# A change to a kernel

A Trainium2 kernel in Tile. Each change is traced through the code before it is run; then its result is given, and at the end why.

## The inputs

From the reference program:

~~~python
D_MODEL = 2048
BATCH = 1
SEQ = 512
DEPTH = 1
CHUNK = 64
Q_BLOCK = 128
SB_HEAD_DIM = 64
SB_WIDTH = D_MODEL // 2
SB_HEADS = SB_WIDTH // SB_HEAD_DIM
CONV_GROUP_DIM = 64
CONV_WIDTH = D_MODEL // 4
CONV_GROUPS = CONV_WIDTH // CONV_GROUP_DIM
CONV_KERNEL = 31
SG_HEAD_DIM = 128
SG_WIDTH = D_MODEL // 4
SG_HEADS = SG_WIDTH // SG_HEAD_DIM
SG_CHUNK = 128
D_MIX = SB_WIDTH + CONV_WIDTH + SG_WIDTH
D_IN_PROJ = 3 * SB_WIDTH + 2 * CONV_WIDTH + 2 * SG_WIDTH
D_FF = ((8 * D_MODEL // 3 + 255) // 256) * 256
FFN_CONV_KERNEL = 3
EPS = 1e-6
kernel_name = 'hybrid_sb_conformer_sgmlp_block'
_first_inputs = setup_inputs
_narrow_inputs = setup_inputs
~~~

The reference program's inputs, by name, type and shape:

~~~text
x: float32 [1, 512, 2048]
mix_norm: float32 [1, 2048]
w_in: float32 [1, 2048, 5120]
conv_w: float32 [1, 31, 512]
conv_b: float32 [1, 512]
conv_ln_g: float32 [1, 512]
conv_ln_b: float32 [1, 512]
sg_v_norm: float32 [1, 512]
sg_w: float32 [1, 4, 128, 128]
sg_b: float32 [1, 4, 128]
merge_norm: float32 [1, 2048]
w_out: float32 [1, 2048, 2048]
ffn_norm: float32 [1, 2048]
w_gate: float32 [1, 2048, 5632]
w_up: float32 [1, 2048, 5632]
ffn_conv_w: float32 [1, 3, 5632]
ffn_conv_b: float32 [1, 5632]
w_down: float32 [1, 5632, 2048]
final_norm: float32 [2048]
~~~

## The kernel

This version passes the check below. Parts that the changes do not touch are left out, as marked.

~~~python
import math
from contextlib import ExitStack
import concourse.bass as bass
import concourse.tile as tile
from concourse import mybir
from concourse.masks import make_identity
from concourse._compat import with_exitstack
F32 = mybir.dt.float32
F32R = mybir.dt.float32r
AF = mybir.ActivationFunctionType
ALU = mybir.AluOpType
P = 128
S = 512
D = 2048
KT = D // P
NT = S // P
DFF = 5632
NF = DFF // P
SBW = 1024
O_K, O_V, O_CV, O_SG = 1024, 2048, 3072, 4096
CVW = 512
SGW = 512
TAPS = 31
EPS = 1e-6
GELU_C = math.sqrt(2.0 / math.pi)
class Issue:
    RATE = {"scalar": (0.2, 0.00083), "vector": (0.12, 0.00104), "gpsimd": (0.15, 0.0012)}
    OPS = {
# ... lines 29 to 36 stand in the diff
        self.seq = 0
        self.scalar = _Engine(self, nc.scalar, "scalar")
        self.vector = _Engine(self, nc.vector, "vector")
        self.gpsimd = _Engine(self, nc.gpsimd, "gpsimd")
    def spawn(self, gen, delay=0.0):
        self.seq += 1
        self.tasks.append([self.now + delay, self.seq, gen])
    def _step(self, t):
        self.now = t[0]
        try:
            d = next(t[2])
            t[0] = self.now + max(d, 0.05)
        except StopIteration:
            self.tasks.remove(t)
        self.now = self.clock
    def pe(self, us):
        self.clock += us
        self.now = self.now + us
    def tick(self):
        self.now = self.clock
        while self.tasks:
            t = min(self.tasks, key=lambda t: (t[0], t[1]))
            if t[0] > self.clock:
                return
            self._step(t)
    def need(self, cond):
        while not cond():
            t = min(self.tasks, key=lambda t: (t[0], t[1]))
            self.clock = max(self.clock, t[0])
            self._step(t)
class _Engine:
    def __init__(self, issue, eng, name):
        self.issue, self.eng, self.name = issue, eng, name
    def __getattr__(self, op):
        f = getattr(self.eng, op)
        def call(*a, **k):
            out = k["out"] if "out" in k else a[0]
            n = 1
            for d in out.shape[1:]:
                n *= d
            fix, per = Issue.RATE[self.name]
# ... lines 78 to 84 stand in the diff
def trunk_kernel(
    ctx: ExitStack,
    tc: tile.TileContext,
    x, mix_norm, w_in, conv_w, conv_b, conv_ln_g, conv_ln_b, sg_v_norm, sg_w, sg_b,
    merge_norm, w_out, ffn_norm, w_gate, w_up, ffn_conv_w, ffn_conv_b, w_down, final_norm,
    out,
):
# ... lines 92 to 98 stand in the diff
    wp = ctx.enter_context(tc.tile_pool(name="wp", bufs=3))
    sb = ctx.enter_context(tc.tile_pool(name="sb", bufs=1))
    psum = ctx.enter_context(tc.tile_pool(name="psum", bufs=1, space=bass.MemoryType.PSUM))
    NS2K = 39
    def s2k(name, dt=F32):
        return sb.tile([P, S], dt, tag="s2k", bufs=NS2K, name=name)
    def mm(name):
        return psum.tile([P, S], F32, tag="mm", bufs=4, name=name)
    def zz(name):
        return psum.tile([P, S], F32, tag="zz", bufs=4, name=name)
    def act_tile(name):
        return act.tile([P, S], F32R, tag="act", name=name)
    def matmul(o, lhsT, rhs, start, stop, f32=False):
        n = 1
        for d in rhs.shape[1:]:
            n *= d
        iss.pe(max(0.00042 * n * (4 if f32 else 1), 0.43 if f32 else 0.109))
        return nc.tensor.matmul(o, lhsT=lhsT, rhs=rhs, start=start, stop=stop, skip_group_check=True)
# ... lines 117 to 153 stand in the diff
    pool.memset(neghalf, -0.5)
    eps_t = const.tile([P, 1], F32, name="eps_t")
    pool.memset(eps_t, EPS)
    def wcols(src, c0, n=KT):
        return [(src, 4 * q, 4, c0, 256) for q in range(n // 4)]
    SB_KT = list(range(8))
    OUT_ORDER = list(range(8, 12)) + SB_KT[:6] + list(range(12, 16)) + SB_KT[6:]
    plan = []
    for half in range(2):
        plan += wcols(w_in, O_CV + 256 * half) + wcols(w_in, O_CV + CVW + 256 * half)
    for g in range(4):
        for o in (O_V, 0, O_K):
            plan += wcols(w_in, o + 256 * g)
    for i in range(4):
        plan += wcols(w_in, O_SG + 256 * i)
    for nb in range(4):
        plan += [(w_out, OUT_ORDER[2 * i], 2, nb * S, S) for i in range(KT // 2)]
    def down_plan(g, nb):
        return [(w_down, 4 * g + 2 * i, 2, nb * S, S) for i in range(2)]
    NG = NF // 4
    for g in range(NG):
        for half in range(2):
            plan += wcols(w_gate, (4 * g + 2 * half) * P)
            plan += down_plan(g - 1, 2 * half) if g else []
            plan += wcols(w_up, (4 * g + 2 * half) * P)
# ... lines 179 to 185 stand in the diff
            src, k0, nk, c0, ncol = plan[i]
            raws[i] = wp.tile([P, nk, ncol], F32, tag="raw", bufs=3, name="w_raw")
            nc.sync.dma_start(
                out=raws[i],
                in_=src[k0 * P : (k0 + nk) * P, c0 : c0 + ncol].rearrange("(k p) c -> p k c", p=P),
            )
    def split(hi, lo, src, hi_eng=None, lo_eng=None):
        if hi_eng is None:
            act_.copy(hi, src)
# ... lines 195 to 249 stand in the diff
    def rstd_wide(out_, ms):
        act_.activation(out_, ms, AF.Ln, bias=eps_t)
        yield act_.activation(out_, out_, AF.Exp, scale=-0.5)
        t = s2k("newton")
        yield pool.tensor_tensor(out=t, in0=out_, in1=out_, op=ALU.mult)
        yield vec.scalar_tensor_tensor(out=t, in0=ms, scalar=EPS, in1=t, op0=ALU.add, op1=ALU.mult)
        pool.tensor_scalar(out=t, in0=t, scalar1=-0.5, scalar2=1.5, op0=ALU.mult, op1=ALU.add)
# ... lines 257 to 273 stand in the diff
        def add(tt, b, src):
            act_.activation(s2k("junk"), src, AF.Square, accum_out=ssq[:, tt, b : b + 1])
        def finish_(tt):
            acc = ssq[:, tt, :]
            pool.tensor_tensor(out=acc[:, 0:2], in0=acc[:, 0:2], in1=acc[:, 2:4], op=ALU.add)
            pool.tensor_tensor(out=acc[:, 0:1], in0=acc[:, 0:1], in1=acc[:, 1:2], op=ALU.add)
            rstd_cols(rs[:, tt : tt + 1], acc[:, 0:1], D)
        return rs, add, finish_
    def token_row(rs, name):
        ps = zz("ps_row")
        for tt in range(NT):
            dg = sb.tile([P, P], F32, tag="diag", bufs=2, name="diag")
            pool.tensor_scalar_mul(dg, ident, rs[:, tt : tt + 1])
            matmul(ps[:, tt * P : (tt + 1) * P], ones_f, dg, True, True, f32=True)
        r = const.tile([P, S], F32, name=f"row_{name}")
        vec.tensor_copy(r, ps)
        return r
    def load_transposed(parts_, b, tag_fn, g0):
        res = []
        for c in range(4):
            ps = tag_fn("ps_tr")
            for tt in range(NT):
                transpose(ps[:, tt * P : (tt + 1) * P], parts_[tt][:, c * P : (c + 1) * P], ident)
            hi, lo = act_tile("hT_hi"), act_tile("hT_lo")
            g = gcol(g0 + 4 * b + c)
            act_.activation(hi, ps, AF.Copy, scale=g)
            vec.scalar_tensor_tensor(
                out=lo, in0=ps, scalar=g, in1=hi.bitcast(F32), op0=ALU.mult, op1=ALU.subtract
# ... lines 302 to 322 stand in the diff
        out=tri_f, in_=tri_f, pattern=[[-1, P]], base=0, channel_multiplier=1,
        compare_op=ALU.is_ge, fill=0.0,
    )
    tri = const.tile([P, P], F32R, name="tri")
    pool_copy(tri, tri_f)
    mask_f = s2k("mask_f")[:, 0 : 3 * P]
    pool.memset(mask_f, 0.0)
    nc.gpsimd.affine_select(
        out=mask_f[:, 0 : 2 * P].rearrange("p (n c) -> p n c", n=2),
        in_=mask_f[:, 0 : 2 * P].rearrange("p (n c) -> p n c", n=2),
        pattern=[[0, 2], [1, P]], base=0, channel_multiplier=-1, compare_op=ALU.is_gt, fill=-1e30,
    )
    mask = const.tile([P, 3 * P], F32R, name="mask")
    pool_copy(mask, mask_f)
    ident_r = const.tile([P, P], F32R, name="ident_r")
    pool_copy(ident_r, ident)
    negones = const.tile([P, P], F32R, name="negones")
    pool.tensor_scalar(out=negones, in0=ones_f, scalar1=-1.0, scalar2=None, op0=ALU.mult)
    rstd1, add1, fin1 = token_stats("x")
    row1 = [None]
    def stats_x():
        for tt in range(NT):
            for b in range(4):
                add1(tt, b, xblk[b][tt])
                yield 0.7
            fin1(tt)
        yield 2.0
# ... lines 350 to 371 stand in the diff
        yield vec.tensor_scalar(
            out=acc, in0=h, scalar1=tap(TAPS - 1), scalar2=gcol(48 + ct), op0=ALU.mult, op1=ALU.add
        )
        for k in range(TAPS - 2, -1, -1):
            sh = TAPS - 1 - k
# ... lines 377 to 417 stand in the diff
            vf = sb.tile([P, 256], F32, tag="vf", bufs=2, name="vf")
            src = banks[tt // 2][:, (tt % 2) * 256 : (tt % 2) * 256 + 256]
            act_.activation(vf, src, AF.Copy, scale=rstd1[:, tt : tt + 1])
            v = sb.tile([P, 4, 2, 64], F32R, tag="v", bufs=8, name="v")
            vfr = vf.rearrange("p (h d) -> p h d", h=4)
            act_.copy(v[:, :, 0, :], vfr)
            vec.tensor_tensor(out=v[:, :, 1, :], in0=vfr, in1=v[:, :, 0, :].bitcast(F32), op=ALU.subtract)
# ... lines 425 to 458 stand in the diff
        pass
    def scores(hd, bank):
        z = zz("z_" + bank)
        hd.z[bank] = z
        for n, (j, c, t0) in enumerate(SEGS[bank]):
            ks = slice(j * P, (j + 1) * P)
            o = z[:, c : c + S - t0]
            matmul(o, hd.k[0][:, ks], hd.q[:, t0:S], n == 0, False)
            matmul(o, hd.k[1][:, ks], hd.q[:, t0:S], False, False)
        c = REAL[bank].start
        matmul(z[:, c : c + 256], ident_r, mask[:, 0:256] if bank == "C" else mask[:, 128:384], False, False)
    def bank_chain(hd, bank):
        scores(hd, bank)
        z, segs, real = hd.z[bank], SEGS[bank], REAL[bank]
        yield 0.2
        e = s2k("e")
        act_.activation(e[:, real], z[:, real], AF.Abs)
        act_.activation(e[:, real], e[:, real], AF.Exp, scale=-1.0)
        yield act_.activation(e[:, real], e[:, real], AF.Ln, bias=1.0)
        yield vec.scalar_tensor_tensor(
            out=e[:, real], in0=z[:, real], scalar=0.0, in1=e[:, real], op0=ALU.max, op1=ALU.add
        )
        sh, sl = s2k("sp_hi", F32R), s2k("sp_lo", F32R)
        if bank == "C":
            pool.memset(sh[:, 0:P].bitcast(F32), 0.0)
            pool.memset(sl[:, 0:P].bitcast(F32), 0.0)
        yield act_.copy(sh[:, real], e[:, real])
        yield vec.tensor_tensor(out=sl[:, real], in0=e[:, real], in1=sh[:, real].bitcast(F32), op=ALU.subtract)
        while (bank == "B" and "C" not in hd.sp) or (bank == "A" and "B" not in hd.sp):
            yield 0.3
        for part in (sh, sl):
            for j, c, t0 in segs:
                w = S - t0
                matmul(z[:, c : c + w], tri, part[:, c : c + w], False, False)
        for pi in range(2):
            if bank == "C":
                offs = ((256, 256, (sh, sl)[pi], 0),)
            else:
                c3 = {"B": 128, "A": 256}[bank]
                offs = ((c3, 256, hd.sp["C"][pi], 0), (c3, 256, hd.sp["C"][pi], 256))
                if bank == "A":
                    offs += ((128, 384, hd.sp["B"][pi], 0),)
            for c, w, src, sc in offs:
                matmul(z[:, c : c + w], negones, src[:, sc : sc + w], False, False)
        hd.sp[bank] = (sh, sl)
        yield 0.2
        wt = s2k("w")
        hd.exps += 1
        yield act_.activation(wt[:, real], z[:, real], AF.Exp)
        wh, wl = s2k("wt_hi", F32R), s2k("wt_lo", F32R)
        if bank == "C":
            pool.memset(wh[:, 0:P].bitcast(F32), 0.0)
            pool.memset(wl[:, 0:P].bitcast(F32), 0.0)
        yield split(wh[:, real], wl[:, real], wt[:, real], hi_eng=vec)
        if bank == "C":
            hd.av = zz("av")
        for pi, part in enumerate((wh, wl)):
            for n, (j, c, t0) in enumerate(segs):
                matmul(
                    hd.av[:, t0:S], hd.v[j][:, hd.h % 4].rearrange("p a d -> p (a d)"), part[:, c : c + S - t0],
                    bank == "C" and n == 0 and pi == 0, False,
                )
        hd.done += 1
    ypairs = {}
    def merge_av(hd):
        while hd.done < 3:
            yield 0.3
        if hd.h % 2 == 0:
            ypairs[hd.h // 2] = s2k("ypair")
        y = ypairs[hd.h // 2]
        a, b = HALF[hd.h % 2]
        yield 0.2
        yield act_.copy(y[a, :], hd.av[b, :])
# ... lines 532 to 542 stand in the diff
            for i, bank in enumerate("CBA"):
                iss.spawn(bank_chain(hd, bank), 1.4 * i)
            iss.spawn(merge_av(hd), 1.0)
            while hd.exps < 3:
                yield 0.3
            yield 0.6
# ... lines 549 to 558 stand in the diff
    def gate_weights():
        yield 6.0
        ps = zz("ps_ws")
        for h in range(4):
            transpose(ps[:, h * P : (h + 1) * P], wraw[:, h * P : (h + 1) * P], ident)
        yield 0.2
# ... lines 565 to 587 stand in the diff
        mx = zz("mixed")
        for n in range(NT):
            matmul(
                mx[:, n * P : (n + 1) * P], vn[n][:, h * P : (h + 1) * P], wst[:, h, :], True, True, f32=True
            )
        yield 0.2
        Y = s2k("sg_y")
        yield vec.scalar_tensor_tensor(
            out=Y.rearrange("p (n i) -> p n i", n=NT), in0=mx.rearrange("p (n i) -> p n i", n=NT),
# ... lines 597 to 620 stand in the diff
        hi, lo = act_tile("yT_hi"), act_tile("yT_lo")
        split(hi, lo, Yn[kt])
        yT[kt] = (hi, lo)
    rstd2, add2, fin2 = token_stats("x1")
    x1 = [[None] * NT for _ in range(4)]
    for kt in OUT_ORDER[:4]:
        out_operand(kt)
# ... lines 628 to 647 stand in the diff
        for tt in range(NT):
            vec.tensor_tensor(out=x1[nb][tt], in0=x1[nb][tt], in1=banks[tt], op=ALU.add)
            add2(tt, nb, x1[nb][tt])
    hT2 = []
    with tc.issue_after(end.ins):
        for nb in range(4):
            hT2 += load_transposed(x1[nb], nb, mm if nb % 2 == 0 else zz, 32)
    for tt in range(NT):
        fin2(tt)
# ... lines 657 to 671 stand in the diff
        return cols_f[k // 2][:, (k % 2) * NF + f : (k % 2) * NF + f + 1]
    prev = None
    for g in range(NG):
        cur = []
        for half in range(2):
            f0 = 4 * g + 2 * half
            gate = proj_t(hT2)
            sil = []
            for m in range(2):
                f = f0 + m
                gs = s2k("ff_g")
                vec.tensor_tensor(out=gs, in0=gate[m], in1=row2, op=ALU.mult)
                c = s2k("ff_c")
                act_.activation(c, gs, AF.Identity, bias=fcol(3, f), scale=fcol(2, f))
                for k in (1, 0):
                    sh = 2 - k
                    vec.scalar_tensor_tensor(
                        out=c[:, sh:S], in0=gs[:, 0 : S - sh], scalar=fcol(k, f), in1=c[:, sh:S],
                        op0=ALU.mult, op1=ALU.add,
                    )
                act_.activation(c, c, AF.Silu)
                sil.append(c)
            if prev is not None:
                down(prev, 2 * half)
            up = proj_t(hT2)
            for m in range(2):
                t = s2k("ff_t")
                vec.tensor_tensor(out=t, in0=up[m], in1=row2, op=ALU.mult)
                pool.tensor_tensor(out=t, in0=t, in1=sil[m], op=ALU.mult)
                th, tl = s2k("t_hi", F32R), s2k("t_lo", F32R)
                split(th, tl, t)
                cur.append((th, tl))
            if prev is not None:
                down(prev, 2 * half + 1)
        prev = cur
    for nb in range(4):
        down(prev, nb)
    fin = [s2k("fin") for _ in range(4)]
    for nb in range(4):
        nc.sync.dma_start(out=fin[nb], in_=final_norm[nb * S : (nb + 1) * S].partition_broadcast(P))
    rstd3, add3, fin3 = token_stats("o")
    for tt in range(NT):
        for nb in range(4):
            add3(tt, nb, x1[nb][tt])
        fin3(tt)
    for tt in range(NT):
        for nb in range(4):
            o = x1[nb][tt]
            vec.scalar_tensor_tensor(
                out=o, in0=o, scalar=rstd3[:, tt : tt + 1], in1=fin[nb], op0=ALU.mult, op1=ALU.mult
            )
            nc.sync.dma_start(out=out[tt * P : (tt + 1) * P, nb * S : (nb + 1) * S], in_=o)
_INS = ['x', 'mix_norm', 'w_in', 'conv_w', 'conv_b', 'conv_ln_g', 'conv_ln_b', 'sg_v_norm', 'sg_w', 'sg_b',
        'merge_norm', 'w_out', 'ffn_norm', 'w_gate', 'w_up', 'ffn_conv_w', 'ffn_conv_b', 'w_down', 'final_norm']
_OUTS = [((1, 512, 2048), 'float32')]
def kernel(**inputs):
# ... lines 728 to 730 left out
    from concourse import mybir as _mybir
    from concourse.bass_utils import run_bass_kernel_spmd as _run
    nc = _bacc.Bacc("TRN2", target_bir_lowering=False, num_devices=1)
    arrays, args = {}, []
    for name in _INS:
        a = _np.ascontiguousarray(inputs[name])
        arrays[f"in_{name}_dram"] = a
        args.append(nc.dram_tensor(f"in_{name}_dram", a.shape, _mybir.dt.from_np(a.dtype), kind="ExternalInput").ap())
    for i, (shape, dtype) in enumerate(_OUTS):
        dt = _mybir.dt.from_np(_np.dtype(dtype))
        args.append(nc.dram_tensor(f"out_{i}_dram", shape, dt, kind="ExternalOutput").ap())
# ... lines 742 to 746 left out
~~~

## The check

Each version is built for the chip and then run in the instruction-level simulator with its race detector on. The run must end, and the outputs must be finite and agree with the reference within bounds. A version can fail by a data race, a semaphore race, a deadlock, NaN or inf, wrong values, a read of memory that it has not written, or a refusal by the build. The simulator fills memory that was never written with NaN and refuses most reads of bytes that still belong to an earlier tile. Tile gives a tile its slot at its first write; tiles of one tag take their slots in the order in which the code first writes them, while other ready work may be reordered; a deadlock over slots is found when the kernel is built. The race detector takes semaphore waits and drains, with what follows from them, as order. Queue order serves between TensorE's matmuls and transposes, except in the row-tile case below; on another engine it does not order a compute instruction's write after an earlier compute instruction's read, whatever the distance. It also counts as data races, when nothing orders them, two engines on one PSUM bank and 32-partition quadrant, reads included; two matmuls from different row tiles of one tiling mode into one bank and quadrant; and two Pool instructions in which different Q7 cores both read or both write the same 16 partitions, the cores being counted from each operand's start partition. A wait on an engine's compute instruction covers its earlier compute instructions. Most reads of SBUF or PSUM bytes last written under another tensor's name are refused, padding included.

## Change 1, to the kernel above

~~~diff
--- before.py
+++ after.py
@@ -29,8 +29,9 @@
         ("vector", "tensor_copy"): 0.00052, ("vector", "reciprocal"): 0.0064,
         ("gpsimd", "tensor_tensor"): 0.0024, ("scalar", "copy"): 0.00083,
     }
-    def __init__(self, nc):
-        self.nc = nc
+    def __init__(self, tc):
+        nc = tc.nc
+        self.tc = tc
         self.now = self.clock = 0.0
         self.free = {"scalar": 0.0, "vector": 0.0, "gpsimd": 0.0}
         self.tasks = []
@@ -78,7 +79,9 @@
             per = Issue.OPS.get((self.name, op), per)
             i = self.issue
             i.free[self.name] = max(i.free[self.name], i.now) + fix + per * n
-            f(*a, **k)
+            ins = f(*a, **k)
+            if self.name == "scalar":
+                i.tc.keep_in_program_order(ins)
             return i.free[self.name] - i.now + 0.1
         return call
 @with_exitstack
@@ -92,7 +95,7 @@
     nc = tc.nc
     x, out = x[0], out[0]
     w_in, w_out, w_gate, w_up, w_down = w_in[0], w_out[0], w_gate[0], w_up[0], w_down[0]
-    iss = Issue(nc)
+    iss = Issue(tc)
     act_, vec, pool = iss.scalar, iss.vector, iss.gpsimd
     const = ctx.enter_context(tc.tile_pool(name="const", bufs=1))
     act = ctx.enter_context(tc.tile_pool(name="act", bufs=32))
@@ -117,37 +120,23 @@
     def transpose(o, in_, identity):
         iss.pe(0.107)
         nc.tensor.transpose(out=o, in_=in_, identity=identity)
-    nc.scalar.preload_act_table_set("natural_log_exp_and_others")
+    def exp_ln_table():
+        iss.free["scalar"] = max(iss.free["scalar"], iss.now) + 2.6
+        tc.keep_in_program_order(nc.scalar.preload_act_table_set("natural_log_exp_and_others"))
+    exp_ln_table()
     ident = const.tile([P, P], F32, name="ident")
     make_identity(nc, ident)
-    rows_a = const.tile([64, P], F32, name="rows_a")
-    for i, v in enumerate((mix_norm, merge_norm, ffn_norm)):
-        nc.scalar.dma_start(out=rows_a[16 * i : 16 * i + 16, :], in_=v[0].rearrange("(k p) -> k p", p=P))
-    for i, v in enumerate((conv_b, conv_ln_g, conv_ln_b, sg_v_norm)):
-        nc.scalar.dma_start(out=rows_a[48 + 4 * i : 52 + 4 * i, :], in_=v[0].rearrange("(k p) -> k p", p=P))
-    xblk = []
-    for b in range(4):
-        t = [s2k(f"x_{b}_{tt}") for tt in range(NT)]
-        for tt in range(NT):
-            nc.sync.dma_start(out=t[tt], in_=x[tt * P : (tt + 1) * P, b * S : (b + 1) * S])
-        xblk.append(t)
-    rows_c = const.tile([TAPS * 4, P], F32, name="rows_c")
-    nc.scalar.dma_start(out=rows_c, in_=conv_w[0].rearrange("k (c p) -> (k c) p", p=P))
-    rows_f = [const.tile([2 * NF, P], F32, name=f"rows_f{i}") for i in range(2)]
-    nc.scalar.dma_start(out=rows_f[0], in_=ffn_conv_w[0, 0:2].rearrange("k (c p) -> (k c) p", p=P))
-    nc.scalar.dma_start(out=rows_f[1][0:NF, :], in_=ffn_conv_w[0, 2].rearrange("(c p) -> c p", p=P))
-    nc.scalar.dma_start(out=rows_f[1][NF : 2 * NF, :], in_=ffn_conv_b[0].rearrange("(c p) -> c p", p=P))
-    sgb = const.tile([P, SGW], F32, name="sgb")
-    nc.scalar.dma_start(out=sgb, in_=sg_b[0].rearrange("h i -> (h i)").partition_broadcast(P))
+    rows_m = const.tile([16, P], F32, name="rows_m")
+    nc.scalar.dma_start(out=rows_m, in_=mix_norm[0].rearrange("(k p) -> k p", p=P))
     def columns(rows, n, name):
         ps = zz(f"ps_{name}")
         transpose(ps[:, 0:n], rows, ident[0:n, 0:n])
         t = const.tile([P, n], F32, name=name)
         vec.tensor_copy(t, ps[:, 0:n])
         return t
-    cols_a = columns(rows_a, 64, "cols_a")
+    cols_m = columns(rows_m, 16, "cols_m")
     def gcol(i):
-        return cols_a[:, i : i + 1]
+        return cols_m[:, i : i + 1] if i < 16 else cols_a[:, i - 16 : i - 15]
     ones_f = const.tile([P, P], F32, name="ones_f")
     pool.memset(ones_f, 1.0)
     neghalf = const.tile([P, 1], F32, name="neghalf")
@@ -179,7 +168,7 @@
             plan += down_plan(g - 1, 2 * half + 1) if g else []
     for nb in range(4):
         plan += down_plan(NG - 1, nb)
-    raws, parts = {}, {}
+    raws, halves = {}, {}
     wpos = [0]
     def w_load(i):
         if i < len(plan):
@@ -195,55 +184,71 @@
         else:
             hi_eng.tensor_copy(hi, src)
         return (lo_eng or vec).tensor_tensor(out=lo, in0=src, in1=hi.bitcast(F32), op=ALU.subtract)
-    def w_split(i):
-        if i < len(plan):
-            raw = raws.pop(i)
-            hi = wp.tile(list(raw.shape), F32R, tag="whi", bufs=2, name="w_hi")
-            lo = wp.tile(list(raw.shape), F32R, tag="wlo", bufs=2, name="w_lo")
-            split(hi, lo, raw)
-            parts[i] = (hi, lo)
-            w_load(i + 2)
+    def w_split(j):
+        i, s = divmod(j, 2)
+        if i >= len(plan):
+            return
+        nk, ncol = plan[i][2] // 2, plan[i][4]
+        hi = wp.tile([P, nk, ncol], F32R, tag="whi", bufs=4, name="w_hi")
+        lo = wp.tile([P, nk, ncol], F32R, tag="wlo", bufs=4, name="w_lo")
+        split(hi, lo, raws[i][:, s * nk : (s + 1) * nk, :])
+        halves[j] = (hi, lo)
+        if s == 1:
+            del raws[i]
+            w_load(i + 3)
     def w_next():
-        i = wpos[0]
+        j = wpos[0]
         wpos[0] += 1
-        return parts.pop(i)
+        return halves.pop(j)
     def w_ahead():
-        w_split(wpos[0])
+        w_split(wpos[0] + 2)
     def mm3(o, lh, ll, rh, rl, first, last):
         matmul(o, lh, rh, first, False)
         matmul(o, lh, rl, False, False)
         return matmul(o, ll, rh, False, last)
-    def proj_t(h):
+    def proj_t(h, hook=None):
         banks = [mm("pt") for _ in range(2)]
-        for kq in range(KT // 4):
-            hi, lo = w_next()
-            for kk in range(4):
-                kt = 4 * kq + kk
-                for m in range(2):
-                    cs = slice(m * P, (m + 1) * P)
-                    mm3(banks[m], hi[:, kk, cs], lo[:, kk, cs], h[kt][0], h[kt][1], kt == 0, kt == KT - 1)
-                if kk == 0:
-                    w_ahead()
-                iss.tick()
+        for kt in range(KT):
+            kk = kt % 2
+            if kk == 0:
+                hi, lo = w_next()
+            for m in range(2):
+                cs = slice(m * P, (m + 1) * P)
+                mm3(banks[m], hi[:, kk, cs], lo[:, kk, cs], h[kt][0], h[kt][1], kt == 0, kt == KT - 1)
+            if kk == 0:
+                w_ahead()
+            if hook:
+                hook(kt)
+            iss.tick()
         return banks
     def proj_n(h):
         banks = [mm("pn") for _ in range(2)]
-        for kq in range(KT // 4):
-            hi, lo = w_next()
-            for kk in range(4):
-                kt = 4 * kq + kk
-                for tt in range(NT):
-                    ts_ = slice(tt * P, (tt + 1) * P)
-                    half = (tt % 2) * 256
-                    mm3(
-                        banks[tt // 2][:, half : half + 256],
-                        h[kt][0][:, ts_], h[kt][1][:, ts_], hi[:, kk, :], lo[:, kk, :],
-                        kt == 0 and tt % 2 == 0, kt == KT - 1,
-                    )
-                if kk == 0:
-                    w_ahead()
+        for kt in range(KT):
+            kk = kt % 2
+            if kk == 0:
+                hi, lo = w_next()
+            for tt in range(NT):
+                ts_ = slice(tt * P, (tt + 1) * P)
+                half = (tt % 2) * 256
+                mm3(
+                    banks[tt // 2][:, half : half + 256],
+                    h[kt][0][:, ts_], h[kt][1][:, ts_], hi[:, kk, :], lo[:, kk, :],
+                    kt == 0 and tt % 2 == 0, kt == KT - 1,
+                )
+            if kk == 0:
+                w_ahead()
+            iss.tick()
+        return banks
+    def rows_by_weight(banks, lhs, first, last, tick=True):
+        hi, lo = w_next()
+        for tt in range(NT):
+            ts_ = slice(tt * P, (tt + 1) * P)
+            end = mm3(banks[tt], lhs[0][:, ts_], lhs[1][:, ts_], hi[:, 0, :], lo[:, 0, :], first, last)
+            if tt == 1:
+                w_ahead()
                 iss.tick()
-        return banks
+        iss.tick()
+        return end
     def rstd_cols(out_, in_, n):
         pool.tensor_scalar(out=out_, in0=in_, scalar1=1.0 / n, scalar2=EPS, op0=ALU.mult, op1=ALU.add)
         return pool.tensor_tensor(out=out_, in0=out_, in1=neghalf.to_broadcast(list(out_.shape)), op=ALU.pow)
@@ -257,17 +262,6 @@
         yield pool.tensor_tensor(out=out_, in0=out_, in1=t, op=ALU.mult)
     def pool_copy(out_, in_):
         return pool.tensor_scalar(out=out_, in0=in_, scalar1=1.0, scalar2=None, op0=ALU.mult)
-    def logistic(t, arg, scale=1.0):
-        yield pool.tensor_scalar(out=t, in0=arg, scalar1=-80.0 / scale, scalar2=None, op0=ALU.max)
-        yield act_.activation(t, t, AF.Exp, scale=-scale)
-        yield pool.tensor_scalar(out=t, in0=t, scalar1=1.0, scalar2=None, op0=ALU.add)
-        yield vec.reciprocal(t, t)
-    def gelu(x_, t):
-        yield act_.activation(t, x_, AF.Square)
-        pool.tensor_scalar(out=t, in0=t, scalar1=0.044715, scalar2=1.0, op0=ALU.mult, op1=ALU.add)
-        pool.tensor_tensor(out=t, in0=t, in1=x_, op=ALU.mult)
-        yield from logistic(t, t, 2.0 * GELU_C)
-        yield pool.tensor_tensor(out=x_, in0=x_, in1=t, op=ALU.mult)
     def token_stats(name):
         ssq = const.tile([P, NT, 4], F32, name=f"ssq_{name}")
         rs = const.tile([P, NT], F32, name=f"rstd_{name}")
@@ -302,21 +296,47 @@
             )
             res.append((hi, lo))
         return res
-    w_load(0)
-    w_load(1)
-    hT = []
+    xblk = []
     for b in range(4):
-        hT += load_transposed(xblk[b], b, mm if b % 2 == 0 else zz, 0)
-        if b == 0:
-            w_split(0)
-    cols_c = columns(rows_c, TAPS * 4, "cols_c")
-    cols_f = [columns(rows_f[i], 2 * NF, f"cols_f{i}") for i in range(2)]
-    ones128 = const.tile([P, P], F32, name="ones128")
-    pool.memset(ones128, 1.0 / 128)
-    ones64 = const.tile([P, P], F32, name="ones64")
-    pool.memset(ones64, 0.0)
-    pool.memset(ones64[0:64, 0:64], 1.0 / 64)
-    pool.memset(ones64[64:128, 64:128], 1.0 / 64)
+        xblk.append([s2k(f"x_{b}_{tt}") for tt in range(NT)])
+        for tt in range(NT):
+            nc.sync.dma_start(out=xblk[b][tt], in_=x[tt * P : (tt + 1) * P, b * S : (b + 1) * S])
+        if b < 3:
+            w_load(b)
+    rows_a = const.tile([48, P], F32, name="rows_a")
+    for i, v in enumerate((merge_norm, ffn_norm)):
+        nc.scalar.dma_start(out=rows_a[16 * i : 16 * i + 16, :], in_=v[0].rearrange("(k p) -> k p", p=P))
+    for i, v in enumerate((conv_b, conv_ln_g, conv_ln_b, sg_v_norm)):
+        nc.scalar.dma_start(out=rows_a[32 + 4 * i : 36 + 4 * i, :], in_=v[0].rearrange("(k p) -> k p", p=P))
+    rows_c = const.tile([TAPS * 4, P], F32, name="rows_c")
+    nc.scalar.dma_start(out=rows_c, in_=conv_w[0].rearrange("k (c p) -> (k c) p", p=P))
+    rows_f = [const.tile([2 * NF, P], F32, name=f"rows_f{i}") for i in range(2)]
+    nc.scalar.dma_start(out=rows_f[0], in_=ffn_conv_w[0, 0:2].rearrange("k (c p) -> (k c) p", p=P))
+    nc.scalar.dma_start(out=rows_f[1][0:NF, :], in_=ffn_conv_w[0, 2].rearrange("(c p) -> c p", p=P))
+    nc.scalar.dma_start(out=rows_f[1][NF : 2 * NF, :], in_=ffn_conv_b[0].rearrange("(c p) -> c p", p=P))
+    sgb = const.tile([P, SGW], F32, name="sgb")
+    nc.scalar.dma_start(out=sgb, in_=sg_b[0].rearrange("h i -> (h i)").partition_broadcast(P))
+    hT = load_transposed(xblk[0], 0, zz, 0)
+    for j in range(3):
+        w_split(j)
+    def next_x(kt):
+        if kt % 4 == 1 and kt < 12:
+            hT.extend(load_transposed(xblk[kt // 4 + 1], kt // 4 + 1, zz, 0))
+    cols_a, cols_c, cols_f = None, None, None
+    def gains(kt):
+        nonlocal cols_a, cols_c, cols_f
+        if kt == 0:
+            cols_a = columns(rows_a, 48, "cols_a")
+            cols_c = columns(rows_c, TAPS * 4, "cols_c")
+            cols_f = [columns(rows_f[i], 2 * NF, f"cols_f{i}") for i in range(2)]
+    ones128 = const.tile([P, P], F32R, name="ones128")
+    pool.tensor_scalar(out=ones128, in0=ones_f, scalar1=1.0 / 128, scalar2=None, op0=ALU.mult)
+    o64 = s2k("o64")[:, 0:P]
+    pool.memset(o64, 0.0)
+    pool.memset(o64[0:64, 0:64], 1.0 / 64)
+    pool.memset(o64[64:128, 64:128], 1.0 / 64)
+    ones64 = const.tile([P, P], F32R, name="ones64")
+    pool_copy(ones64, o64)
     tri_f = s2k("tri_f")[:, 0:P]
     pool.memset(tri_f, -1.0)
     nc.gpsimd.affine_select(
@@ -350,22 +370,24 @@
         row1[0] = token_row(rstd1, "x")
     iss.spawn(stats_x())
     Yn = [None] * KT
+    def col_sum(o, ones, t):
+        hi, lo = s2k("cs_hi", F32R), s2k("cs_lo", F32R)
+        yield split(hi, lo, t, hi_eng=vec)
+        matmul(o, ones, hi, True, False)
+        matmul(o, ones, lo, False, True)
+        yield 0.2
     def finish(kt, Y, ones):
         sq = s2k("sq")
         yield act_.activation(sq, Y, AF.Square)
         ss = zz("ss")
-        matmul(ss, ones, sq, True, True, f32=True)
-        yield 0.2
+        yield from col_sum(ss, ones, sq)
         yield from rstd_wide(sq, ss)
         yn = s2k("Yn")
         yield vec.scalar_tensor_tensor(
             out=yn, in0=Y, scalar=gcol(16 + kt), in1=sq, op0=ALU.mult, op1=ALU.mult
         )
         Yn[kt] = yn
-    def conv_tile(ct, a, s):
-        yield from logistic(s, s)
-        h = a
-        yield pool.tensor_tensor(out=h, in0=a, in1=s, op=ALU.mult)
+    def conv_tile(ct, h):
         acc = s2k("cv_acc")
         def tap(k):
             return cols_c[:, 4 * k + ct : 4 * k + ct + 1]
@@ -377,41 +399,55 @@
             yield vec.scalar_tensor_tensor(
                 out=acc[:, sh:S], in0=h[:, 0 : S - sh], scalar=tap(k), in1=acc[:, sh:S], op0=ALU.mult, op1=ALU.add
             )
+        return acc
+    def conv_norm(acc):
         mu = zz("mu")
-        matmul(mu, ones64, acc, True, True, f32=True)
-        yield 0.2
+        yield from col_sum(mu, ones64, acc)
         yield vec.tensor_tensor(out=acc, in0=acc, in1=mu, op=ALU.subtract)
         sq = s2k("cv_sq")
         yield act_.activation(sq, acc, AF.Square)
         var = zz("var")
-        matmul(var, ones64, sq, True, True, f32=True)
-        yield 0.2
+        yield from col_sum(var, ones64, sq)
         yield from rstd_wide(sq, var)
         yield pool.tensor_tensor(out=acc, in0=acc, in1=sq, op=ALU.mult)
-        yield act_.activation(acc, acc, AF.Identity, bias=gcol(56 + ct), scale=gcol(52 + ct))
-        Y = s2k("cv_y")
-        yield from logistic(Y, acc)
-        yield pool.tensor_tensor(out=Y, in0=Y, in1=acc, op=ALU.mult)
-        yield from finish(8 + ct, Y, ones64)
-    conv_in = []
+    conv_in, conv_out = [], []
     def conv_worker():
         for ct in range(4):
             while len(conv_in) <= ct:
-                yield 2.0
-            yield from conv_tile(ct, *conv_in[ct])
+                yield 1.0
+            acc = yield from conv_tile(ct, conv_in[ct])
+            yield from conv_norm(acc)
+            conv_out.append(acc)
+        for ct in range(4):
+            w = act_.activation(
+                conv_out[ct], conv_out[ct], AF.Silu, bias=gcol(56 + ct), scale=gcol(52 + ct)
+            )
+        exp_ln_table()
+        yield w
+        for ct in range(4):
+            yield from finish(8 + ct, conv_out[ct], ones64)
+    def glu(a, s):
+        for m in range(2):
+            w = act_.activation(s[m], s[m], AF.Sigmoid)
+        exp_ln_table()
+        yield w
+        for m in range(2):
+            yield pool.tensor_tensor(out=a[m], in0=a[m], in1=s[m], op=ALU.mult)
+            conv_in.append(a[m])
     iss.spawn(conv_worker())
+    def by_row(banks, name):
+        res = [s2k(name) for _ in banks]
+        for m, t in enumerate(res):
+            w = vec.tensor_tensor(out=t, in0=banks[m], in1=row1[0], op=ALU.mult)
+        return res, w
     for half in range(2):
-        banks = proj_t(hT)
-        a_sb = []
-        for m in range(2):
-            t = s2k("cv_a")
-            vec.tensor_tensor(out=t, in0=banks[m], in1=row1[0], op=ALU.mult)
-            a_sb.append(t)
-        banks = proj_t(hT)
-        for m in range(2):
-            t = s2k("cv_g")
-            vec.tensor_tensor(out=t, in0=banks[m], in1=row1[0], op=ALU.mult)
-            conv_in.append((a_sb[m], t))
+        banks = proj_t(hT, next_x if half == 0 else None)
+        if half == 0:
+            gains(0)
+            iss.need(lambda: row1[0] is not None)
+        a_sb, _ = by_row(banks, "cv_a")
+        g_sb, w = by_row(proj_t(hT), "cv_g")
+        iss.spawn(glu(a_sb, g_sb), w)
     def evac_v(banks):
         tiles = []
         for tt in range(NT):
@@ -425,34 +461,29 @@
             tiles.append(v)
         return tiles
     HALF = [(slice(0, 64), slice(64, 128)), (slice(64, 128), slice(0, 64))]
-    def evac_q(banks):
-        fs, res = [], []
-        for m in range(2):
-            fs.append(s2k("q_f"))
-            vec.scalar_tensor_tensor(
-                out=fs[m], in0=banks[m], scalar=0.125, in1=row1[0], op0=ALU.mult, op1=ALU.mult
-            )
-        for f in fs:
-            for a, b in HALF:
-                qt = s2k("qt", F32R)
-                act_.copy(qt[a, :], f[a, :])
-                vec.tensor_tensor(out=qt[b, :], in0=f[a, :], in1=qt[a, :].bitcast(F32), op=ALU.subtract)
-                res.append(qt)
-        return res
-    def evac_k(banks):
-        fs, res = [], []
-        for m in range(2):
-            fs.append(s2k("k_f"))
-            vec.tensor_tensor(out=fs[m], in0=banks[m], in1=row1[0], op=ALU.mult)
-        for f in fs:
-            for a, b in HALF:
-                k1, k2 = s2k("k1", F32R), s2k("k2", F32R)
-                act_.copy(k1[a, :], f[a, :])
-                vec.tensor_tensor(out=k2[a, :], in0=f[a, :], in1=k1[a, :].bitcast(F32), op=ALU.subtract)
-                pool_copy(k1[b, :], k1[a, :].bitcast(F32))
-                pool_copy(k2[b, :], k2[a, :].bitcast(F32))
-                res.append((k1, k2))
-        return res
+    heads_in = []
+    def stack_q(f, i):
+        a, b = HALF[i]
+        qt = s2k("qt", F32R)
+        yield act_.copy(qt[a, :], f[a, :])
+        yield vec.tensor_tensor(out=qt[b, :], in0=f[a, :], in1=qt[a, :].bitcast(F32), op=ALU.subtract)
+        return qt
+    def stack_k(f, i):
+        a, b = HALF[i]
+        k1, k2 = s2k("k1", F32R), s2k("k2", F32R)
+        yield act_.copy(k1[a, :], f[a, :])
+        pool_copy(k1[b, :], k1[a, :].bitcast(F32))
+        yield vec.tensor_tensor(out=k2[a, :], in0=f[a, :], in1=k1[a, :].bitcast(F32), op=ALU.subtract)
+        yield pool_copy(k2[b, :], k2[a, :].bitcast(F32))
+        return k1, k2
+    def stack_group(qf, kf, v):
+        for hl in range(4):
+            q = yield from stack_q(qf[hl // 2], hl % 2)
+            k = yield from stack_k(kf[hl // 2], hl % 2)
+            heads_in.append((q, k, v))
+            while len(heads_in) > started[0] + 1:
+                yield 1.0
+    started = [0]
     SEGS = {"C": ((3, 0, 256), (2, 256, 256)), "B": ((1, 0, 128),), "A": ((0, 0, 0),)}
     REAL = {"C": slice(128, 512), "B": slice(0, 384), "A": slice(0, 512)}
     class Head:
@@ -532,11 +563,11 @@
         yield vec.tensor_tensor(out=y[a, :], in0=y[a, :], in1=hd.av[a, :], op=ALU.add)
         if hd.h % 2 == 1:
             yield from finish(hd.h // 2, y, ones64)
-    heads_in = []
     def attention_worker():
         for h in range(16):
             while len(heads_in) <= h:
                 yield 1.0
+            started[0] += 1
             hd = Head()
             hd.h, (hd.q, hd.k, hd.v) = h, heads_in[h]
             hd.z, hd.sp, hd.exps, hd.done = {}, {}, 0, 0
@@ -549,10 +580,14 @@
     iss.spawn(attention_worker())
     for g in range(4):
         v = evac_v(proj_n(hT))
-        q = evac_q(proj_t(hT))
-        k = evac_k(proj_t(hT))
-        for i in range(4):
-            heads_in.append((q[i], k[i], v))
+        banks = proj_t(hT)
+        qf = [s2k("q_f") for _ in range(2)]
+        for m in range(2):
+            vec.scalar_tensor_tensor(
+                out=qf[m], in0=banks[m], scalar=0.125, in1=row1[0], op0=ALU.mult, op1=ALU.mult
+            )
+        kf, w = by_row(proj_t(hT), "k_f")
+        iss.spawn(stack_group(qf, kf, v), w)
     wst = const.tile([P, 4, P], F32, name="wst")
     wraw = s2k("wraw")
     nc.scalar.dma_start(out=wraw.rearrange("p (h j) -> p h j", h=4), in_=sg_w[0].rearrange("h i j -> i h j"))
@@ -565,23 +600,20 @@
         yield vec.tensor_copy(wst, ps.rearrange("p (h i) -> p h i", h=4))
         pool.memset(wst[64:128, :, 0:64], 0.0)
     iss.spawn(gate_weights())
-    def gate_u(t):
-        yield from gelu(t, s2k("gelu"))
-    def gate_v(dst):
-        yield from gelu(dst, s2k("gelu")[:, 0:256])
-        st = sb.tile([P, 2], F32, tag="sgst", bufs=4, name="sgst")
-        for i in range(2):
-            junk = sb.tile([P, P], F32, tag="sgj", bufs=2, name="sgj")
-            w = act_.activation(junk, dst[:, i * P : (i + 1) * P], AF.Square, accum_out=st[:, i : i + 1])
+    def gate_v(half):
+        st = sb.tile([P, NT, 2], F32, tag="sgst", bufs=2, name="sgst")
+        for tt in range(NT):
+            dst = vn[tt][:, 256 * half : 256 * half + 256]
+            for i in range(2):
+                junk = sb.tile([P, P], F32, tag="sgj", bufs=2, name="sgj")
+                w = act_.activation(junk, dst[:, i * P : (i + 1) * P], AF.Square, accum_out=st[:, tt, i : i + 1])
         yield w
-        rstd_cols(st, st, P)
-        for i in range(2):
-            sl = dst[:, i * P : (i + 1) * P]
-            w = pool.tensor_scalar(out=sl, in0=sl, scalar1=st[:, i : i + 1], scalar2=None, op0=ALU.mult)
+        yield rstd_cols(st, st, P)
+        for tt in range(NT):
+            for i in range(2):
+                sl = vn[tt][:, (2 * half + i) * P : (2 * half + i + 1) * P]
+                w = vec.tensor_scalar(out=sl, in0=sl, scalar1=st[:, tt, i : i + 1], scalar2=None, op0=ALU.mult)
         yield w
-    def gate_v_half(half):
-        for tt in range(NT):
-            yield from gate_v(vn[tt][:, 256 * half : 256 * half + 256])
         for i in range(2):
             yield from gate_mix(2 * half + i)
     def gate_mix(h):
@@ -597,24 +629,24 @@
             scalar=gcol(60 + h), in1=sgb[:, None, h * P : (h + 1) * P].to_broadcast([P, NT, P]),
             op0=ALU.mult, op1=ALU.add,
         )
-        yield pool.tensor_tensor(out=Y, in0=Y, in1=uT[h], op=ALU.mult)
+        yield vec.tensor_tensor(out=Y, in0=Y, in1=uT[h], op=ALU.mult)
         iss.spawn(finish(12 + h, Y, ones128))
     vn = [s2k("sg_v") for _ in range(NT)]
     uT = []
     for half in range(2):
-        banks = proj_t(hT)
-        for m in range(2):
-            t = s2k("sg_u")
-            vec.tensor_tensor(out=t, in0=banks[m], in1=row1[0], op=ALU.mult)
-            uT.append(t)
-            iss.spawn(gate_u(t), 0.7)
+        res, _ = by_row(proj_t(hT), "sg_u")
+        uT += res
     for half in range(2):
         banks = proj_n(hT)
         for tt in range(NT):
             dst = vn[tt][:, 256 * half : 256 * half + 256]
             src = banks[tt // 2][:, (tt % 2) * 256 : (tt % 2) * 256 + 256]
-            act_.activation(dst, src, AF.Copy, scale=rstd1[:, tt : tt + 1])
-        iss.spawn(gate_v_half(half), 0.5)
+            w = act_.activation(dst, src, AF.Gelu_apprx_tanh, scale=rstd1[:, tt : tt + 1])
+        if half == 0:
+            for t in uT:
+                w = act_.activation(t, t, AF.Gelu_apprx_tanh)
+        exp_ln_table()
+        iss.spawn(gate_v(half), w)
     yT = {}
     def out_operand(kt):
         iss.need(lambda: Yn[kt] is not None)
@@ -628,20 +660,11 @@
     for nb in range(4):
         tag_fn = mm if nb % 2 == 0 else zz
         banks = [tag_fn("po") for _ in range(NT)]
-        for kp in range(KT // 2):
-            hi, lo = w_next()
-            for kk in range(2):
-                kt = OUT_ORDER[2 * kp + kk]
-                if nb == 0 and 2 * kp + kk + 4 < KT:
-                    out_operand(OUT_ORDER[2 * kp + kk + 4])
-                first, last = kp == 0 and kk == 0, kp == KT // 2 - 1 and kk == 1
-                for tt in range(NT):
-                    ts_ = slice(tt * P, (tt + 1) * P)
-                    end = mm3(banks[tt], yT[kt][0][:, ts_], yT[kt][1][:, ts_], hi[:, kk, :], lo[:, kk, :], first, last)
-                if kk == 0:
-                    w_ahead()
-                iss.tick()
-            if kp == KT // 2 - 3:
+        for n, kt in enumerate(OUT_ORDER):
+            if nb == 0 and n + 4 < KT:
+                out_operand(OUT_ORDER[n + 4])
+            end = rows_by_weight(banks, yT[kt], n == 0, n == KT - 1)
+            if n == KT - 5:
                 for tt in range(NT):
                     x1[nb][tt] = s2k("x1")
                     nc.sync.dma_start(out=x1[nb][tt], in_=x[tt * P : (tt + 1) * P, nb * S : (nb + 1) * S])
@@ -657,15 +680,8 @@
     row2 = token_row(rstd2, "x1")
     def down(tT, nb):
         banks = [zz("pd") for _ in range(NT)]
-        for fp in range(2):
-            hi, lo = w_next()
-            for kk in range(2):
-                f = 2 * fp + kk
-                for tt in range(NT):
-                    ts_ = slice(tt * P, (tt + 1) * P)
-                    mm3(banks[tt], tT[f][0][:, ts_], tT[f][1][:, ts_], hi[:, kk, :], lo[:, kk, :], f == 0, f == 3)
-                if kk == 0:
-                    w_ahead()
+        for f in range(4):
+            rows_by_weight(banks, tT[f], f == 0, f == 3)
         for tt in range(NT):
             vec.tensor_tensor(out=x1[nb][tt], in0=x1[nb][tt], in1=banks[tt], op=ALU.add)
     def fcol(k, f):
~~~

### Trace

1. Hunks in order.
- `Issue` takes `tc`; every ScalarE compute instruction goes through `keep_in_program_order`.
- `exp_ln_table` reloads the table set; `rows_m`/`cols_m` hold 16 gains; `gcol` splits at 16.
- `w_split` works on halves: tags `whi`/`wlo` bufs 4, `raw` bufs 3, `w_load(i + 3)`, look-ahead 2.
- `proj_t`, `proj_n` rewritten; new `rows_by_weight`.
- `logistic`, `gelu` removed; Sigmoid, Silu, Gelu_apprx_tanh used.
- x loads and weight loads interleave on the sync queue; `next_x` transposes inside the first projection, all on `zz`; `gains`; `ones128`, `ones64` become F32R.
- `col_sum`; `conv_worker` holds four `acc`; `glu`, `by_row`.
- `stack_q`, `stack_k`, `stack_group`, `started`.
- `gate_v` with `sgst` [P,4,2] bufs 2; output and down projections use `rows_by_weight`.

2. Weight halves. The prologue splits j=0,1,2. j=1 has s=1 and loads plan 3. First `w_next` pops 0, `wpos`=1, `w_ahead` splits 3. Pop n splits n+3, so halves n..n+3 are alive: 4 against `bufs=4`. Half n+3 takes the slot of half n-1, whose matmuls are already written. For `wcols` entries nk=4//2=2, half [128,2,256], kk=kt%2; 8 halves per projection cover 4 plan entries, and half j holds rows 2j,2j+1 = kt, kt+1. For `w_out`/`w_down` nk=1, half [128,1,512], read as `hi[:, 0, :]`. `OUT_ORDER` pairs (8,9),(10,11),(0,1),(2,3),(4,5),(12,13),(14,15),(6,7) are consecutive rows, so half s matches `OUT_ORDER[2i+s]`. `rows_by_weight` calls `w_ahead` once, at tt==1. At the end `i >= len(plan)` returns.

3. Raw slots. Loads 0,1,2 fill three slots. Load i+3 is written after both halves of raw i are split, so its slot is released by instructions earlier in program order. Space: `whi` 4×2 KiB against 2×4 KiB before, unchanged. `const` gains `rows_m` 512 B; the junk of `logistic` and `gelu` only lowers s2k use.

4. `gcol`. i=16 gives `cols_a[:,0]` (merge_norm), i=32 gives column 16 (ffn_norm), i=48 gives column 32 (conv_b), 52→36, 56→40 (ln_b as bias, ln_g as scale), 60→44. These match `rows_a[32 + 4 * i ...]`. `gcol` reads `cols_a` of the enclosing scope, which `gains` rebinds through `nonlocal`. The first use above 16 is `gcol(48 + ct)` in `conv_tile`, after `conv_in` is filled, well after `gains(0)`. `tap` and `fcol` likewise come later.

5. `next_x`. Hooks fire at kt=1,5,9 and load blocks 1,2,3, so `hT[4]` exists before kt=4, `hT[8]` before 8, `hT[12]` before 12. `h` is the same list object. Each `ps_tr` on `zz` is read at once by ScalarE then VectorE, with `lo` depending on `hi`. `token_row` inside a tick also writes and drains its `zz` tile at once. `iss.need` guards `row1[0]` before `by_row`.

6. New Pool instructions. Does any adjacent pair have different Q7 cores on the same 16 partitions? `o64`: a full memset, then `[0:64, 0:64]`, then `[64:128, 64:128]`, then `pool_copy` reading it all. The third is written by cores counted from partition 64, over bytes of the first; these are tracked write-after-write and read-after-write dependencies on one tile. The Trainium skill, "GPSIMD Engine Reference", states consecutive Pool instructions are no barrier, so the second and third memsets matter: they touch partitions 0-63 and 64-127, which are disjoint. In `stack_k`, head i=0 copies `k1[0:64]`→`k1[64:128]`, head i=1 the reverse on other tiles; `k2` copy follows a wait on VectorE. Different tiles, and partitions read by core c are 16c+start. A pair such as k2 copy of head 0 (reads 0-63, writes 64-127) and k1 copy of head 1 (reads 64-127, writes 0-63) has no two readers or two writers on common partitions. A full-width Pool instruction beside a shifted copy touches other tensors' bytes. `pool.memset(sh[:, 0:P]...)` now can sit next to such a copy, writing 64-127 with cores 4-7 while the copy uses cores 0-3, but on distinct tiles; whether the detector counts distinct tiles is not shown.

7. `col_sum`. `hi` is written by VectorE, `lo` = t − hi, both full [128,512] F32R; 1/64 and 1/128 are powers of two and exact in F32R. `matmul(..., True, False)` then `(False, True)` follow with no yield between them, on a private `zz` bank. `ss` holds its bank through `rstd_wide`, whose `scalar_tensor_tensor` has one PSUM input.

8. `zz` slots, 4. One head holds z_C, z_B, z_A and `av`. `av` is allocated after exp of C is written, so z_C is done. z_A's last reader waits in Python for B and C. Conv or `finish` tiles can make five alive in emission order: does the fifth's first write, on TensorE, block matmuls needed to free a slot? Holders `mu`, `var`, `ss` are freed by ScalarE/VectorE/Pool work only, after their matmuls. The new constraint is ScalarE in program order: if a ScalarE instruction reading the fifth tile precedes the one that frees a slot, a cycle forms. Case: A, B, av, ss alive is four; next head's z_C is written only after `hd.exps` reaches 3, when A and B have had their last reads written. Then C', av, ss, and B' 1.4 later; `av` is freed by `merge_av` shortly after `done` reaches 3. A second `ss` or `var` can overlap, and its `Ln` would follow the holder's ScalarE reads only if emitted later; the exact interleave depends on the timing model and cannot be run fully by hand.

9. s2k slots, 39. Start: 16 x tiles, o64, tri_f, mask_f, junk. Attention: `stack_group` throttles to one head ahead, 3 tiles each, plus qf/kf 4 per group, four `acc`, finished `Yn` up to 12, about 6 per bank chain. If groups run ahead of heads, two `stack_group` tasks could interleave `heads_in`. A group takes three projections of roughly 21 µs each, 63 µs; four heads at about 10 µs each finish stacking sooner, so order holds. The old eager form held 12 stacked tiles per group; this one holds 6 to 10.

10. Tag `v` bufs 8 holds two groups; group g+2's ScalarE copy needs group g's AV matmuls, long since emitted by the estimate in step 9.

11. Activations. `glu` computes a·sigmoid(s); Silu(scale·acc+bias) equals the old Identity plus logistic product. The Trainium skill, "ScalarE: Activation LUTs", states the back end places a load before any activation needing one; sigmoid's budget is 40 ULP. `uT` is gelu'd at half 0 before `gate_v(0)` is spawned. `st` [P,4,2] is fully written by eight `accum_out` before `rstd_cols`; VectorE reads it as a pointer scalar under a tracked dependency. `gate_mix` reads only scaled columns h·128. `down` now ticks, with no tasks left since every `Yn` was needed.

12. Weighing. Indices, halves, gains and first writes close. No fault is certain. The riskiest item is a slot deadlock on `zz` or `s2k` under ordered ScalarE; `while hd.exps < 3` and `while len(heads_in) > started[0] + 1` bound it. A pass is the forecast, a build-time deadlock the next most likely.

Verdict before the run: it passes the check (chance of passing: 62 in 100).

### Result

The version deadlocked.

~~~text
DeadlockException: Deadlock detected!
Tile ss_5062 (needed by I-5091, InstMatmult from kernel.py::119) is waiting for a slot of tag 'zz' of pool 'psum' (bufs=4); all of that tag's slots are held by av_5001, z_A_5050, z_B_5026, z_C_5010.
Tile w_raw_5124 (needed by I-5125, InstDMACopy from kernel.py::177) is waiting for a slot of tag 'raw' of pool 'wp' (bufs=3); all of that tag's slots are held by w_raw_4888, w_raw_4939, w_raw_5048.
If the tiles on a line above must be live at the same time, raise bufs= for their tag or give some of them another tag.
  line 758, in kernel: with _tile.TileContext(nc) as tc:
~~~

## Trying a fix

`ss_5062` is first written by matmul I-5091. The four `zz` slots then belong to `av_5001`, evidently the previous head's, and to one head's `z_C_5010`, `z_B_5026` and `z_A_5050`. All four still have accesses written after I-5091. `rstd_wide` writes its `Ln` of `ss` before the ScalarE reads that would free them, and `i.tc.keep_in_program_order(ins)` now forbids those reads to pass it: a cycle. The waiting `w_raw_5124` follows, since the weight split's ScalarE copies queue there too. Step 8 saw this risk but left it open. One repair is to keep at most four `zz` tiles alive in emission order while keeping ScalarE ordered, since PSUM has no ninth bank. Delaying only the next head would leave two side sums overlapping, so every background user needs the count: `ss`, `mu`, `var`, `mixed`, `ps_ws` and the heads.

~~~diff
--- before.py
+++ after.py
@@ -110,4 +110,9 @@
     def zz(name):
         return psum.tile([P, S], F32, tag="zz", bufs=4, name=name)
+    zz_live = [0]
+    def zz_slot():
+        while zz_live[0] >= 4:
+            yield 0.3
+        zz_live[0] += 1
     def act_tile(name):
         return act.tile([P, S], F32R, tag="act", name=name)
@@ -259,4 +264,5 @@
         yield pool.tensor_tensor(out=t, in0=out_, in1=out_, op=ALU.mult)
         yield vec.scalar_tensor_tensor(out=t, in0=ms, scalar=EPS, in1=t, op0=ALU.add, op1=ALU.mult)
+        zz_live[0] -= 1
         pool.tensor_scalar(out=t, in0=t, scalar1=-0.5, scalar2=1.5, op0=ALU.mult, op1=ALU.add)
         yield pool.tensor_tensor(out=out_, in0=out_, in1=t, op=ALU.mult)
@@ -380,4 +386,5 @@
         sq = s2k("sq")
         yield act_.activation(sq, Y, AF.Square)
+        yield from zz_slot()
         ss = zz("ss")
         yield from col_sum(ss, ones, sq)
@@ -402,9 +409,12 @@
         return acc
     def conv_norm(acc):
+        yield from zz_slot()
         mu = zz("mu")
         yield from col_sum(mu, ones64, acc)
         yield vec.tensor_tensor(out=acc, in0=acc, in1=mu, op=ALU.subtract)
+        zz_live[0] -= 1
         sq = s2k("cv_sq")
         yield act_.activation(sq, acc, AF.Square)
+        yield from zz_slot()
         var = zz("var")
         yield from col_sum(var, ones64, sq)
@@ -500,4 +510,5 @@
         matmul(z[:, c : c + 256], ident_r, mask[:, 0:256] if bank == "C" else mask[:, 128:384], False, False)
     def bank_chain(hd, bank):
+        yield from zz_slot()
         scores(hd, bank)
         z, segs, real = hd.z[bank], SEGS[bank], REAL[bank]
@@ -537,4 +548,6 @@
         hd.exps += 1
         yield act_.activation(wt[:, real], z[:, real], AF.Exp)
+        if bank != "C":
+            zz_live[0] -= 1
         wh, wl = s2k("wt_hi", F32R), s2k("wt_lo", F32R)
         if bank == "C":
@@ -562,4 +575,5 @@
         yield act_.copy(y[a, :], hd.av[b, :])
         yield vec.tensor_tensor(out=y[a, :], in0=y[a, :], in1=hd.av[a, :], op=ALU.add)
+        zz_live[0] -= 1
         if hd.h % 2 == 1:
             yield from finish(hd.h // 2, y, ones64)
@@ -594,4 +608,5 @@
     def gate_weights():
         yield 6.0
+        yield from zz_slot()
         ps = zz("ps_ws")
         for h in range(4):
@@ -599,4 +614,5 @@
         yield 0.2
         yield vec.tensor_copy(wst, ps.rearrange("p (h i) -> p h i", h=4))
+        zz_live[0] -= 1
         pool.memset(wst[64:128, :, 0:64], 0.0)
     iss.spawn(gate_weights())
@@ -618,4 +634,5 @@
             yield from gate_mix(2 * half + i)
     def gate_mix(h):
+        yield from zz_slot()
         mx = zz("mixed")
         for n in range(NT):
@@ -630,4 +647,5 @@
             op0=ALU.mult, op1=ALU.add,
         )
+        zz_live[0] -= 1
         yield vec.tensor_tensor(out=Y, in0=Y, in1=uT[h], op=ALU.mult)
         iss.spawn(finish(12 + h, Y, ones128))
~~~

A fifth background tile is now written only after all accesses of one earlier tile are written, so ordered ScalarE work cannot close the cycle. `av` inherits bank C's place and asks for none; the side users release theirs without asking for another, so the Python waits end. The delays shift emission: with 39 `s2k` and 8 `v` slots, a later head could expose a second slot deadlock that the first one hid. That leaves a moderately favourable outlook. Chance of passing: 63 in 100.

The patched version passed the check.

The run confirms that counting `zz` tiles removes the deadlock and that no second slot deadlock follows; it tested no hunk alone and was not on a chip. The cause reads the `Ln` order from the code, not from the message. "every background user needs the count" is too wide: `ps_row` is uncounted but drained in its own step. The patch cures the fault; a task that waits only writes its instructions later. Bank B's unguarded use of `hd.av` merits a wait.

## Why change 1 failed

Tile frees a slot only after all accesses of its tile, and first writes of a tag keep code order. With ScalarE pinned to program order, a ScalarE instruction that depends on a new tile must therefore come after the ScalarE instructions that the release of that tile's slot depends on; otherwise the two wait for each other. The bare `zz(...)` calls stood in the passing kernel too; there ScalarE work could be reordered past a stalled `Ln`.

On a chip. The build stops while the instructions are being ordered, so no program exists and nothing reaches a chip.

The trace in hindsight. Step 8 named the mechanism, "if a ScalarE instruction reading the fifth tile precedes the one that frees a slot, a cycle forms", and left it open. It assumed that "`av` is freed by `merge_av` shortly after `done` reaches 3" and set no bound on the count after B'.

The printed code gives no such bound. `hd.exps += 1` comes in the same step as bank A's `Exp`, before its `split` and its AV matmuls. If the next head is already stacked, its A task can start about 0.6 + 2.8 later, whether or not `merge_av` has copied. So `av`, C', B' and A' can fill the four slots, and any `ss`, `mu` or `var` is a fifth. The exact interleave depends on the timing model, but the missing bound was visible.

Step 12 was false in saying that `while hd.exps < 3` and the `started` loop "bound it". The first covers only the z banks of one head, and the second covers stacked s2k tiles. Step 9 was also false in saying that `stack_group` "throttles to one head ahead": it waits only when `len(heads_in)` exceeds `started[0] + 1`, so two stacked heads can stand unstarted. That miscount did not cause this deadlock. Step 6's open Pool question concerns lines that the patched version keeps, and it passed.

To carry over. When a change pins an engine to program order, count the tiles of each tag that interleaved tasks can have alive in emission order. If no line caps that count at `bufs`, and a pinned instruction that depends on the new tile can be written before pinned instructions that free its slot, do not rely on a timing estimate to rule out a slot deadlock.
